# A change to a kernel

A Trainium2 kernel in Tile. Each change is traced through the code before it is run; then its result is given, and at the end why.

## The inputs

From the reference program:

~~~python
D_MODEL = 1024
BATCH = 1
SEQ = 512
DEPTH = 2
N_MIXERS = 2
N_SSD = (DEPTH + 1) // 2
N_GMLP = DEPTH // 2
SSD_EXPAND = 2
SSD_INNER = SSD_EXPAND * D_MODEL
SSD_HEADDIM = 64
SSD_HEADS = SSD_INNER // SSD_HEADDIM
SSD_GROUPS = 8
SSD_STATE = 128
SSD_CONV_DIM = SSD_INNER + 2 * SSD_GROUPS * SSD_STATE
SSD_IN_DIM = 2 * SSD_INNER + 2 * SSD_GROUPS * SSD_STATE + SSD_HEADS
CONV_K = 4
CHUNK = 128
DT_MIN = 0.001
DT_MAX = 0.1
GMLP_INNER = 2 * D_MODEL
GMLP_GROUPS = 16
GMLP_GROUP_DIM = GMLP_INNER // GMLP_GROUPS
GMLP_CHUNK = 128
FFN_DIM = int(math.ceil((8 * D_MODEL / 3) / 256) * 256)
PLE_DIM = 256
RMS_EPS = 1e-6
LN_EPS = 1e-5
kernel_name = 'hybrid_ssd_gmlp_trunk'
_first_inputs = setup_inputs
_narrow_inputs = setup_inputs
~~~

## The kernel

This version passes the check below.

~~~python
from contextlib import ExitStack
import concourse.bass as bass
import concourse.tile as tile
from concourse import mybir
from concourse.masks import make_identity
from concourse._compat import with_exitstack
F32 = mybir.dt.float32
F32R = mybir.dt.float32r
AF = mybir.ActivationFunctionType
ALU = mybir.AluOpType
P = 128
S = 512
DM = 1024
KD = DM // P
FF = 2816
NCH = 4
SI = 2048
RMS_EPS = 1e-6
LN_EPS = 1e-5
PRI = 400
def f32(ap):
    return ap.bitcast(F32)
class Weights:
    def __init__(self, tc, raw_pool, hl_pool, ahead=2):
        self.tc, self.nc, self.raw_pool, self.hl_pool, self.ahead = tc, tc.nc, raw_pool, hl_pool, ahead
        self.raws, self.units = [], []
        self.loaded = self.split = self.taken = 0
        self.tiles = {}
    def add(self, dmas, views):
        r = len(self.raws)
        self.raws.append([dmas, None])
        for v in views:
            self.units.append((r, v))
    def _load(self, r):
        while self.loaded <= min(r, len(self.raws) - 1):
            raw = self.raw_pool.tile([P, 2048], F32, tag="wraw", name=f"wraw{self.loaded}")
            for dst, src in self.raws[self.loaded][0]:
                self.nc.sync.dma_start(out=dst(raw), in_=src)
            self.raws[self.loaded][1] = raw
            self.loaded += 1
    def _split(self, i):
        nc = self.nc
        while self.split <= min(i, len(self.units) - 1):
            n = self.split
            r, view = self.units[n]
            self._load(r + 1)
            src = view(self.raws[r][1])
            a, b = src.shape[1], src.shape[2]
            hi = self.hl_pool.tile([P, 1024], F32R, tag="whi", name=f"whi{n}")
            lo = self.hl_pool.tile([P, 1024], F32R, tag="wlo", name=f"wlo{n}")
            hi = hi[:, : a * b].rearrange("p (a b) -> p a b", b=b)
            lo = lo[:, : a * b].rearrange("p (a b) -> p a b", b=b)
            nc.scalar.activation(hi, src, AF.Copy)
            (nc.vector if n > 1 else nc.gpsimd).tensor_tensor(lo, src, f32(hi), op=ALU.subtract)
            self.tiles[n] = (hi, lo)
            self.split += 1
    def get(self, n=1, ahead=None):
        i = self.taken
        with self.tc.high_priority(offset=min(PRI, 50 * i)):
            self._split(i + max(n, self.ahead) if ahead is None else i + n - 1 + ahead)
        self.taken += n
        return [self.tiles.pop(i + j) for j in range(n)]
@with_exitstack
def trunk(ctx: ExitStack, tc: tile.TileContext, x, p, norm_mix, norm_ffn, ssd_w_in, ssd_conv_w,
          ssd_conv_b, ssd_dt_bias, ssd_a_log, ssd_d, ssd_norm_w, ssd_w_out, gmlp_w_in, gmlp_b_in,
          gmlp_ln_w, gmlp_ln_b, gmlp_w_s, gmlp_b_s, gmlp_w_out, ffn_w_gate, ffn_w_up, ffn_w_down,
          ple_w_proj, ple_norm, ple_gate_norm, ple_w_gate, final_norm, out):
    nc = tc.nc
    act = nc.scalar.activation
    tt = nc.vector.tensor_tensor
    stt = nc.vector.scalar_tensor_tensor
    mm = nc.tensor.matmul
    cp = ctx.enter_context(tc.tile_pool(name="cp", bufs=1))
    hp = ctx.enter_context(tc.tile_pool(name="hp", bufs=1))
    raw_pool = ctx.enter_context(tc.tile_pool(name="wr", bufs=2))
    hl_pool = ctx.enter_context(tc.tile_pool(name="wh", bufs=3))
    wk = ctx.enter_context(tc.tile_pool(name="wk", bufs=1))
    psp = ctx.enter_context(tc.tile_pool(name="psp", bufs=8, space=bass.MemoryType.PSUM))
    names = iter(range(10**6))
    BUFS = {"zs": 4, "acc": 2, "xsT": 4, "BT": 1, "CT": 2, "Btok": 1, "xdt": 2, "xdd": 1,
            "prev": 1, "x3": 1, "csb": 2, "lm": 2, "cbm": 1, "yt": 1, "u": 2, "sq": 2, "rs": 2}
    def work(tag, dt=F32):
        return wk.tile([P, S], dt, tag=tag, name=f"{tag}_{next(names)}", bufs=BUFS[tag])
    def slot(tag, dt=F32):
        return hp.tile([P, S], dt, tag=tag, name=f"{tag}_{next(names)}")
    sets = ["x", "g"]
    def xslot(k):
        return slot(f"{sets[0]}h{k}", F32R), slot(f"{sets[0]}l{k}", F32R)
    def gslot(k):
        return slot(f"{sets[1]}h{k}", F32R), slot(f"{sets[1]}l{k}", F32R)
    def bank():
        return psp.tile([P, S], F32, tag="ps", name=f"ps_{next(names)}")
    W = Weights(tc, raw_pool, hl_pool)
    def add_cols(src, col, kb, cols, units=None):
        v = src.rearrange("(k p) n -> p k n", p=P)
        W.add([(lambda t, kb=kb, cols=cols: t[:, : kb * cols].rearrange("p (k n) -> p k n", n=cols),
                v[:, :, col : col + cols])],
              [lambda t, kb=kb, cols=cols, m=m: t[:, : kb * cols].rearrange("p (k n) -> p k n", n=cols)
               [:, :, m * P : (m + 1) * P] for m in range(cols // P)])
    def add_proj(i):
        v = ple_w_proj[i].rearrange("(k p) n -> p k n", p=P)
        W.add([(lambda t: t.rearrange("p (k n) -> p k n", n=DM), v)],
              [lambda t, m=m: t.rearrange("p (k n) -> p k n", n=DM)[:, :, m * S : (m + 1) * S] for m in range(2)])
    def add_rows(src, row, kb):
        v = src[row * P : (row + kb) * P].rearrange("(k p) n -> p k n", p=P)
        W.add([(lambda t: t.rearrange("p (k n) -> p k n", n=DM), v)],
              [lambda t, m=m: t.rearrange("p (k n) -> p k n", n=DM)[:, :, m * S : (m + 1) * S] for m in range(2)])
    def add_halves(src, col, n):
        for j in range(n):
            for h2 in range(2):
                v = src[h2 * S : (h2 + 1) * S, col + j * S : col + (j + 1) * S]
                W.add([(lambda t: t.rearrange("p (k n) -> p k n", n=S), v.rearrange("(k p) n -> p k n", p=P))],
                      [lambda t, m=m: t.rearrange("p (k n) -> p k n", n=S)[:, 2 * m : 2 * m + 2] for m in range(2)])
    w_in0 = ssd_w_in[0]
    w_in0v = w_in0.rearrange("(k p) n -> p k n", p=P)
    def add_ffn(i):
        for part in FFN_PARTS:
            for j in range(part[0], part[1], 2):
                if i and j == 8:
                    add_proj(1)
                add_cols(ffn_w_gate[i], j * P, KD, 256)
                add_cols(ffn_w_up[i], j * P, KD, 256)
            kb = part[1] - part[0]
            for m in range(4):
                add_cols(ffn_w_down[i][part[0] * P : part[1] * P], m * 256, kb, 256)
    FFN_PARTS = ((0, 8), (8, 16), (16, 22))
    def add_dt():
        v128 = lambda t: t[:, :1024].rearrange("p (k n) -> p k n", n=P)
        W.add([(lambda t: v128(t)[:, :, :32], w_in0v[:, :, 6144:6176]),
               (lambda t: v128(t)[:, :, 32:], w_in0v[:, :, 6048:6144])], [v128])
    def add_group(g):
        W.add([(lambda t: t.rearrange("p (k n) -> p k n", n=256)[:, :, :P], w_in0v[:, :, 4096 + g * P : 4096 + (g + 1) * P]),
               (lambda t: t.rearrange("p (k n) -> p k n", n=256)[:, :, P:], w_in0v[:, :, 5120 + g * P : 5120 + (g + 1) * P])],
              [lambda t, m=m: t.rearrange("p (k n) -> p k n", n=256)[:, :, m * P : (m + 1) * P] for m in range(2)])
        if g == 5:
            for m in range(4):
                add_cols(ssd_w_out[0][0:1024], m * 256, 8, 256)
        if g == 0:
            add_dt()
        add_cols(w_in0, 2048 + g * 256, KD, 256)
        add_cols(w_in0, g * 256, KD, 256)
    for g in range(8):
        add_group(g)
    for m in range(4):
        add_cols(ssd_w_out[0][1024:1792], m * 256, 6, 256)
    add_proj(0)
    add_rows(ssd_w_out[0], 14, 2)
    add_ffn(0)
    for m in range(4):
        add_cols(ple_w_gate[0], m * 256, KD, 256)
    add_halves(gmlp_w_in[0], 2048, 4)
    for half in range(2):
        for j in range(4):
            add_cols(gmlp_w_in[0], half * 1024 + j * 256, KD, 256)
        for m in range(4):
            add_cols(gmlp_w_out[0][half * 1024 : (half + 1) * 1024], m * 256, 8, 256)
    add_ffn(1)
    add_halves(ple_w_gate[1], 0, 2)
    ident = cp.tile([P, P], F32, name="ident")
    make_identity(nc, ident)
    ones = cp.tile([P, P], F32, name="ones")
    nc.vector.memset(ones, 1.0)
    ones_r = cp.tile([P, P], F32R, name="ones_r")
    nc.vector.tensor_copy(ones_r, ones)
    U = cp.tile([P, P], F32, name="U")
    nc.gpsimd.memset(U, 1.0)
    nc.gpsimd.affine_select(out=U, in_=U, pattern=[[1, P]], compare_op=ALU.is_ge, fill=0.0, base=0, channel_multiplier=-1)
    Lm = cp.tile([P, P], F32, name="Lm")
    nc.gpsimd.memset(Lm, 1.0)
    nc.gpsimd.affine_select(out=Lm, in_=Lm, pattern=[[-1, P]], compare_op=ALU.is_gt, fill=0.0, base=0, channel_multiplier=1)
    eps6 = cp.tile([P, 1], F32, name="eps6")
    nc.vector.memset(eps6, RMS_EPS)
    eps5 = cp.tile([P, 1], F32, name="eps5")
    nc.vector.memset(eps5, LN_EPS)
    rowN, rowA, rowB, rowC = work("csb")[:, :P], work("Btok")[:, :P], work("cbm")[:, :P], work("prev")[:, :P]
    nc.scalar.dma_start(out=rowN[:16], in_=norm_mix.rearrange("i (b q) -> (i b) q", q=P))
    x_tok = []
    for c in range(NCH):
        a, b = slot(f"gh{2 * c}"), slot(f"gh{2 * c + 1}")
        nc.sync.dma_start(out=a, in_=x[0, c * P : (c + 1) * P, :S])
        nc.sync.dma_start(out=b, in_=x[0, c * P : (c + 1) * P, S:])
        x_tok.append((a, b))
    W._load(0)
    q = nc.sync
    q.dma_start(out=rowA, in_=ssd_conv_w[0].rearrange("j (b q) -> (j b) q", q=P))
    nc.vector.memset(rowB[:32], 0.0)
    for dst, src in (((16, 32), norm_ffn.rearrange("i (b q) -> (i b) q", q=P)),
                     ((32, 64), ssd_conv_b[0].rearrange("(b q) -> b q", q=P)),
                     ((64, 80), ssd_norm_w[0].rearrange("(b q) -> b q", q=P)),
                     ((80, 96), ple_norm.rearrange("i (b q) -> (i b) q", q=P)),
                     ((112, 128), ple_gate_norm.rearrange("i (b q) -> (i b) q", q=P))):
        q.dma_start(out=rowB[dst[0] : dst[1]], in_=src)
    d2 = cp.tile([P, 2], F32, name="d2")
    q.dma_start(out=d2[96:112], in_=ssd_d[0].rearrange("(b h) -> b h", h=2))
    nc.vector.tensor_copy(rowB[96:112].rearrange("b (h e) -> b h e", e=64),
                          d2[96:112].unsqueeze(2).to_broadcast([16, 2, 64]))
    dtb = cp.tile([P, 32], F32, name="dtb")
    q.dma_start(out=dtb, in_=ssd_dt_bias.partition_broadcast(P).rearrange("q o h -> q (o h)"))
    for dst, src in (((0, 8), final_norm.rearrange("(b q) -> b q", q=P)),
                     ((8, 24), gmlp_b_in[0, 0:2048].rearrange("(b q) -> b q", q=P)),
                     ((24, 40), gmlp_ln_w[0].rearrange("(b q) -> b q", q=P)),
                     ((40, 56), gmlp_ln_b[0].rearrange("(b q) -> b q", q=P))):
        q.dma_start(out=rowC[dst[0] : dst[1]], in_=src)
    p_tok = [None, None]
    def load_p(i, t):
        for j in range(2):
            nc.gpsimd.dma_start(
                out=t[j].rearrange("q (c d) -> q c d", d=256),
                in_=p[i, 0, j * 256 : (j + 1) * 256].rearrange("(c q) d -> q c d", q=P))
        p_tok[i] = t
    def tr(ps, src):
        nc.tensor.transpose(ps, src, ident)
    pcols = cp.tile([P, 4, P], F32, name="pcols")
    def mm3(ps, wh, wl, xh, xl, start, stop):
        mm(ps, wh, xh, start=start, stop=False)
        mm(ps, wh, xl, start=False, stop=False)
        mm(ps, wl, xh, start=False, stop=stop)
    def split(src, hi, lo):
        act(hi, src, AF.Copy)
        tt(lo, src, f32(hi), op=ALU.subtract)
    def stat(accum, eps, tag="BT"):
        hi, lo = work(tag, F32R), work("rs", F32R)
        split(accum, hi, lo)
        ps = bank()
        mm(ps, ones_r, lo, start=True, stop=False)
        mm(ps, ones_r, hi, start=False, stop=True)
        rs = work("rs")
        act(rs, ps, AF.Sqrt, bias=eps)
        nc.vector.reciprocal(rs, rs)
        return rs
    def rstd_tok(accum, eps=eps6):
        t = wk.tile([P, NCH, 2], F32, tag="rt", name=f"rt_{next(names)}", bufs=4)
        ps = bank()
        for c in range(NCH):
            mm(ps[:, 2 * c : 2 * c + 2], accum[:, c * P : (c + 1) * P], ones[:, :2], start=True, stop=True)
        flat = t.rearrange("q c o -> q (c o)")
        act(flat, ps[:, : 2 * NCH], AF.Sqrt, bias=eps)
        nc.vector.reciprocal(flat, flat)
        return t
    def on_rows(t, copy=nc.scalar.copy):
        ps = bank()
        for c in range(NCH):
            tr(ps[:, c * P : (c + 1) * P], t[:, c, 0:1].to_broadcast([P, P]))
        rs = work("rs")
        copy(rs, ps)
        return rs
    def embed_p(i, spare):
        for kb in range(2):
            ps = bank()
            for c in range(NCH):
                tr(ps[:, c * P : (c + 1) * P], p_tok[i][c // 2][:, (c % 2) * 256 + kb * P : (c % 2) * 256 + (kb + 1) * P])
            t = work("acc")
            nc.vector.tensor_copy(t, ps)
            split(t, *spare[kb])
    def ple_embed(i, spare):
        (ph, pl) = zip(*spare)
        E, accum = [], None
        for m2 in range(2):
            (wh, wl), = W.get()
            for mi in range(4):
                m = m2 * 4 + mi
                ps = bank()
                for k in range(2):
                    mm3(ps, wh[:, k, mi * P : (mi + 1) * P], wl[:, k, mi * P : (mi + 1) * P], ph[k], pl[k], k == 0, k == 1)
                e = slot(f"e{m}")
                nc.vector.tensor_scalar_mul(e, ps, pcol(80 + i * 8 + m))
                if accum is None:
                    accum = work("yt")
                    act(accum, ps, AF.Square, scale=1.0 / 32)
                else:
                    sq = work("sq")
                    act(sq, ps, AF.Square, scale=1.0 / 32)
                    nc.gpsimd.tensor_tensor(accum, accum, sq, op=ALU.add)
                E.append(e)
        def finish():
            rs = stat(accum, eps6)
            for m in range(8):
                nc.gpsimd.tensor_tensor(E[m], E[m], rs, op=ALU.mult)
            yield
        return E, finish()
    def sq_accum(src, accum, k, scale=1.0 / 32):
        sq = work("sq")
        act(sq, src, AF.Square, scale=scale)
        if accum is None:
            return sq
        nc.gpsimd.tensor_tensor(sq, sq, accum, op=ALU.add)
        return sq
    def pcol(n):
        return pcols[:, 1, n : n + 1]
    def pcolC(n):
        return pcols[:, 2, n : n + 1]
    def pcolN(n):
        return pcols[:, 3, n : n + 1]
    def to_columns(j, rows, n):
        ps = bank()
        nc.tensor.transpose(ps[:, :n], rows[:n], ident[:n, :n])
        nc.vector.tensor_copy(pcols[:, j, :n], ps[:, :n])
    H = [None] * KD
    Xh, Xl = [None] * KD, [None] * KD
    ss = cp.tile([P, NCH], F32, name="ss")
    ss2 = cp.tile([P, NCH, 2], F32, name="ss2")
    rtok = cp.tile([P, NCH, 1], F32, name="rtok")
    to_columns(3, rowN, 16)
    xT = [bank() for _ in range(KD - 1)]
    def tr_x(ps, k, c):
        tr(ps[:, c * P : (c + 1) * P], x_tok[c][k // 4][:, (k % 4) * P : (k % 4 + 1) * P])
    for c in range(NCH):
        one = slice(c, c + 1)
        stt(slot("e6"), x_tok[c][0], 1.0 / DM, x_tok[c][0], op0=ALU.mult, op1=ALU.mult, accum_out=ss2[:, c, 0:1])
        act(slot("e7"), x_tok[c][1], AF.Square, scale=1.0 / 32, accum_out=ss2[:, c, 1:2])
        tt(ss[:, one], ss2[:, c, 0:1], ss2[:, c, 1:2], op=ALU.add)
        act(rtok[:, c], ss[:, one], AF.Sqrt, bias=eps6)
        nc.vector.reciprocal(rtok[:, c], rtok[:, c])
        for k in range(KD - 1):
            tr_x(xT[k], k, c)
    rs = on_rows(rtok, nc.vector.tensor_copy)
    for k in range(KD):
        if k == KD - 1:
            xT.append(bank())
            for c in range(NCH):
                tr_x(xT[k], k, c)
        t = work("acc")
        stt(t, xT[k], pcolN(k), rs, op0=ALU.mult, op1=ALU.mult)
        Xh[k], Xl[k] = xslot(k)
        act(Xh[k], t, AF.Copy)
        (nc.gpsimd if k % 2 else nc.vector).tensor_tensor(Xl[k], t, f32(Xh[k]), op=ALU.subtract)
        H[k] = slot(f"h{k}")
        act(H[k], xT[k], AF.Copy)
    class Norm:
        def __init__(self, col, swap=False):
            self.col, self.accum, self.tok, self.rs = col, None, None, None
            if swap:
                nonlocal Xh, Xl
                Xh, Xl = [None] * KD, [None] * KD
                sets.reverse()
        def block(self, k):
            w = self.col(k)
            Xh[k], Xl[k] = xslot(k)
            act(Xh[k], H[k], AF.Identity, scale=w)
            stt(Xl[k], H[k], w, f32(Xh[k]), op0=ALU.mult, op1=ALU.subtract)
            self.accum = sq_accum(H[k], self.accum, k)
        def rstd(self):
            if self.rs is None:
                self.rs = stat(self.accum, eps6)
            return self.rs
    def gemm(n, KB, hi, lo, evac, outer=0, tick=None, ahead=None):
        m = 0
        while m < n:
            cnt = outer if m == 0 and outer > 1 else 1
            us = W.get(cnt, ahead)
            pss = [bank() for _ in range(cnt)]
            for k in range(KB):
                if tick is not None and k % (KB // 2 // cnt) == 0:
                    tick()
                for (wh, wl), ps in zip(us, pss):
                    mm3(ps, wh[:, k], wl[:, k], hi[k], lo[k], k == 0, k == KB - 1)
            for ps in pss:
                evac(m, ps)
                m += 1
    def conv_silu(b, ps, dst):
        a = work("acc")
        act(a, ps, AF.Identity, scale=pcols[:, 0, 96 + b : 97 + b], bias=pcol(32 + b))
        for j in (2, 1, 0):
            d = 3 - j
            stt(a[:, d:], ps[:, : S - d], pcols[:, 0, j * 32 + b : j * 32 + b + 1], a[:, d:], op0=ALU.mult, op1=ALU.add)
        act(dst, a, AF.Silu)
    GH, GL = [None] * KD, [None] * KD
    grp = {}
    def in_proj(g):
        d = {"xs": [], "zs": []}
        grp[g] = d
        def bc(m, ps):
            t = work("CT" if m else "BT")
            conv_silu((24 if m else 16) + g, ps, t)
            d["C" if m else "B"] = t
        def xs(m, ps):
            t = work("xsT")
            conv_silu(2 * g + m, ps, t)
            d["xs"].append(t)
        def z(m, ps):
            t = work("zs")
            act(t, ps, AF.Silu)
            d["zs"].append(t)
        return bc, xs, z
    def hb(t, g, c0, c1):
        return t[:, c0:c1, 4 * g : 4 * g + 4].unsqueeze(3).to_broadcast([P, c1 - c0, 4, 64])
    def v3(t):
        return t.rearrange("q (h e) -> q h e", e=64)
    def v4(t):
        return t.rearrange("q (c h e) -> q c h e", h=4, e=64)
    def hc(t, g, c, n=64):
        return t[:, c, 4 * g : 4 * g + 4].unsqueeze(2).to_broadcast([P, 4, n])
    def ssd(g):
        d = grp.pop(g)
        BT, CT, xsT, zs = d["B"], d["C"], d["xs"], d["zs"]
        sl = [slice(c * P, (c + 1) * P) for c in range(NCH)]
        segs, csbs = {}, {}
        def load(c):
            csbs[c] = work("csb")
            nc.gpsimd.dma_start(out=csbs[c].rearrange("q (h l) -> q h l", l=P),
                                in_=cs_dram[c, 4 * g : 4 * g + 4].partition_broadcast(P))
        def seg(c):
            csb = csbs.pop(c)
            for hh in range(4):
                o = csb[:, hh * P : (hh + 1) * P]
                nc.vector.tensor_scalar(o, o, cs[:, c, 4 * g + hh : 4 * g + hh + 1], 0.0, op0=ALU.subtract, op1=ALU.min)
            lm = work("lm")
            act(lm, csb, AF.Exp)
            l3 = lm.rearrange("q (h l) -> q h l", l=P)
            tt(l3, l3, cbm[:, sl[c]].unsqueeze(1).to_broadcast([P, 4, P]), op=ALU.mult)
            segs[c] = lm
        def y(c, yt):
            lm = segs.pop(c)
            psy = bank()
            for hh in range(4):
                mm(psy[:, hh * 64 : (hh + 1) * 64], lm[:, hh * P : (hh + 1) * P],
                   xdt[c // 2][:, (c % 2) * 256 + hh * 64 : (c % 2) * 256 + (hh + 1) * 64], start=True, stop=True)
            if c == 0:
                nc.vector.tensor_copy(yt, psy[:, :256])
            else:
                mm(psy[:, 256:], CT[:, sl[c]], prev[c - 1], start=True, stop=True)
                tt(v3(yt), v3(psy[:, 256:]), hc(ecs, g, c), op=ALU.mult)
                tt(yt, yt, psy[:, :256], op=ALU.add)
        us = []
        def tail(c2, yt):
            ps = bank()
            for cc in range(2):
                for b in range(2):
                    tr(ps[:, b * 256 + cc * P : b * 256 + (cc + 1) * P], yt[:, cc * 256 + b * P : cc * 256 + (b + 1) * P])
            for b in range(2):
                if c2 == 0:
                    us.append(work("u"))
                o = us[b][:, c2 * 256 : (c2 + 1) * 256]
                stt(o, xsT[b][:, c2 * 256 : (c2 + 1) * 256], pcol(96 + 2 * g + b), ps[:, b * 256 : (b + 1) * 256],
                    op0=ALU.mult, op1=ALU.add)
                tt(o, o, zs[b][:, c2 * 256 : (c2 + 1) * 256], op=ALU.mult)
        load(0)
        load(1)
        yield 2
        ps = bank()
        for c in range(NCH):
            mm(ps[:, sl[c]], BT[:, sl[c]], CT[:, sl[c]], start=True, stop=True)
        cbm = work("cbm")
        tt(cbm.rearrange("q (c l) -> q c l", l=P), ps.rearrange("q (c l) -> q c l", l=P),
           U.unsqueeze(1).to_broadcast([P, NCH, P]), op=ALU.mult)
        ps = bank()
        for c in range(NCH):
            tr(ps[:, sl[c]], BT[:, sl[c]])
        Btok = work("Btok")
        act(Btok, ps, AF.Copy)
        xdt = []
        for c2 in range(2):
            ps = bank()
            for cc in range(2):
                for b in range(2):
                    tr(ps[:, cc * 256 + b * P : cc * 256 + (b + 1) * P], xsT[b][:, sl[2 * c2 + cc]])
            t = work("xdt")
            tt(v4(t), v4(ps), hb(dt, g, 2 * c2, 2 * c2 + 2), op=ALU.mult)
            xdt.append(t)
        x01, p01, x3 = work("xdd"), work("prev"), work("x3")
        nc.gpsimd.tensor_tensor(v4(x01), v4(xdt[0]), hb(dec, g, 0, 2), op=ALU.mult)
        nc.gpsimd.tensor_tensor(v3(x3[:, :256]), v3(xdt[1][:, :256]), hc(dec, g, 2), op=ALU.mult)
        xdd = [x01[:, :256], x01[:, 256:], x3[:, :256]]
        prev = [p01[:, :256], p01[:, 256:], x3[:, 256:]]
        seg(0)
        load(2)
        seg(1)
        load(3)
        yield 3
        pst = [bank(), bank()]
        for c in range(3):
            mm(pst[c // 2][:, (c % 2) * 256 : (c % 2 + 1) * 256], Btok[:, sl[c]], xdd[c], start=True, stop=True)
        nc.vector.tensor_copy(prev[0], pst[0][:, :256])
        for c in (1, 2):
            nc.gpsimd.tensor_tensor(v3(prev[c]), v3(prev[c - 1]), hc(cd, g, c), op=ALU.mult)
            tt(prev[c], prev[c], pst[c // 2][:, (c % 2) * 256 : (c % 2 + 1) * 256], op=ALU.add)
        yield 1
        yt = work("yt")
        y(0, yt[:, :256])
        seg(2)
        yield 2
        y(1, yt[:, 256:])
        seg(3)
        yield 2
        tail(0, yt)
        yt = work("yt")
        y(2, yt[:, :256])
        yield 2
        y(3, yt[:, 256:])
        yield 2
        tail(1, yt)
        accum = sq_accum(us[1], sq_accum(us[0], None, 0, scale=1.0 / 16), 1, scale=1.0 / 16)
        yield 4
        rs = stat(accum, eps5, "sq")
        for b in range(2):
            k = 2 * (g % 4) + b
            GH[k], GL[k] = gslot(k)
            stt(us[b], us[b], pcol(64 + 2 * g + b), rs, op0=ALU.mult, op1=ALU.mult)
            split(us[b], GH[k], GL[k])
    def add_h(m, ps):
        tt(H[m], H[m], ps, op=ALU.add)
    bc, xs, z = in_proj(0)
    def first_bc(m, ps):
        if m == 0:
            to_columns(0, rowA, P)
            to_columns(1, rowB, P)
            to_columns(2, rowC, 56)
        bc(m, ps)
    gemm(2, KD, Xh, Xl, first_bc, outer=2, ahead=0)
    alog = work("Btok")[:, :32]
    q.dma_start(out=alog, in_=ssd_a_log.partition_broadcast(P).rearrange("q o h -> q (o h)"))
    dtT = work("lm")
    gemm(1, KD, Xh, Xl, lambda m, ps: nc.vector.tensor_copy(dtT[:32], ps[:32]))
    gemm(1, KD, Xh, Xl, xs)
    ps_dt = bank()
    for c in range(NCH):
        nc.tensor.transpose(ps_dt[:, c * 32 : (c + 1) * 32], dtT[:32, c * P : (c + 1) * P], ident[:32, :32])
    def ct(name):
        return cp.tile([P, NCH, 32], F32, name=name)
    tmp = work("xdd").rearrange("q (n c h) -> q n c h", c=NCH, h=32)
    v, e_, s_, s2 = (tmp[:, n] for n in range(4))
    dt, da = ct("dt"), ct("da")
    tt(v, ps_dt[:, :P].rearrange("q (c h) -> q c h", h=32), dtb.unsqueeze(1).to_broadcast([P, NCH, 32]), op=ALU.add)
    act(s_, v, AF.Abs)
    act(e_, s_, AF.Exp, scale=-1.0)
    nc.vector.tensor_scalar_add(s_, e_, 2.0)
    nc.vector.reciprocal(s_, s_)
    tt(s_, s_, e_, op=ALU.mult)
    tt(s2, s_, s_, op=ALU.mult)
    nc.vector.tensor_scalar_mul(dt, s2, 2.0 / 17)
    for n in (15, 13, 11, 9, 7, 5, 3, 1):
        stt(dt, dt, 2.0 / n, s_ if n == 1 else s2, op0=ALU.add, op1=ALU.mult)
    stt(dt, v, 0.0, dt, op0=ALU.max, op1=ALU.add)
    act(alog, alog, AF.Exp)
    stt(da, dt, -1.0, alog.unsqueeze(1).to_broadcast([P, NCH, 32]), op0=ALU.mult, op1=ALU.mult)
    cs, ecs, dec, cd = ct("cs"), ct("ecs"), ct("dec"), ct("cd")
    cs_dram = ctx.enter_context(tc.tile_pool(name="dr", bufs=1, space=bass.MemoryType.DRAM)).tile([NCH, 32, P], F32, name="cs_dram")
    def decays():
        ps = bank()
        flat = [t.rearrange("q c h -> q (c h)") for t in (da, cs, ecs, dec, cd)]
        for j, mat in enumerate((U, Lm, ones)):
            mm(ps[:, j * P : (j + 1) * P], mat, flat[0], start=True, stop=True)
        nc.vector.tensor_copy(flat[1], ps[:, :P])
        for j in range(3):
            act(flat[2 + j], ps[:, j * P : (j + 1) * P], AF.Exp)
    def spread():
        ps = bank()
        for c in range(NCH):
            nc.tensor.transpose(ps[:32, c * P : (c + 1) * P], cs[:, c], ident)
        csT = work("lm")
        nc.vector.tensor_copy(csT[:32], ps[:32])
        nc.sync.dma_start(out=cs_dram.rearrange("c h l -> h c l"), in_=csT[:32].rearrange("h (c l) -> h c l", l=P))
    load_p(0, [slot("e6"), slot("e7")])
    gemm(1, KD, Xh, Xl, lambda m, ps: xs(1, ps))
    gemm(1, KD, Xh, Xl, lambda m, ps: z(0, ps))
    later = [lambda: None, decays]
    gemm(1, KD, Xh, Xl, lambda m, ps: z(1, ps), tick=lambda: later.pop(0)())
    running = []
    def tick():
        for r in list(running):
            r[0] -= 1
            if r[0] == 0:
                r[0] = next(r[1], None)
                if r[0] is None:
                    running.remove(r)
    begin = {0: 14, 1: 12, 7: 6}
    now = [0]
    def tock():
        for g in list(grp):
            if 12 * g + begin.get(g, 8) == now[0]:
                running.append([1, ssd(g)])
        now[0] += 1
        tick()
    now[0] = 12
    for g in range(1, 8):
        bc, xs, z = in_proj(g)
        for b, evac in enumerate((bc, bc, xs, xs, z, z)):
            gemm(1, KD, Xh, Xl, lambda m, ps: evac(b % 2, ps), tick=tock)
            if g == 1 and b == 0:
                spread()
            if g == 5 and b == 1:
                gemm(8, 8, GH, GL, add_h)
    spare = [xslot(k) for k in range(2)]
    embed_p(0, spare)
    gemm(8, 6, GH, GL, add_h, outer=2, tick=tick)
    while running:
        tick()
    E, finish_e = ple_embed(0, spare)
    assert not running
    nf = Norm(lambda k: pcol(16 + k))
    for m2 in range(2):
        (wh, wl), = W.get()
        pss = [bank() for _ in range(4)]
        for mi, ps in enumerate(pss):
            sl = slice(mi * P, (mi + 1) * P)
            for k in range(2):
                mm3(ps, wh[:, k, sl], wl[:, k, sl], GH[6 + k], GL[6 + k], k == 0, k == 1)
        for mi, ps in enumerate(pss):
            add_h(4 * m2 + mi, ps)
            nf.block(4 * m2 + mi)
    def ffn(norm, after, early):
        for pi, (b0, b1) in enumerate(FFN_PARTS):
            for j in range(b0, b1, 2):
                if norm.rs is not None:
                    next(early, None)
                gate = [None, None]
                def on_gate(m, ps):
                    rs = norm.rstd()
                    a = work("acc")
                    tt(a, ps, rs, op=ALU.mult)
                    s = work("zs")
                    act(s, a, AF.Silu)
                    nc.gpsimd.tensor_tensor(s, s, rs, op=ALU.mult)
                    gate[m] = s
                def on_up(m, ps):
                    k = j - b0 + m
                    t = work("xsT")
                    tt(t, ps, gate[m], op=ALU.mult)
                    GH[k], GL[k] = gslot(k)
                    split(t, GH[k], GL[k])
                gemm(2, KD, Xh, Xl, on_gate, outer=2 if j == 0 else 0)
                gemm(2, KD, Xh, Xl, on_up)
            def on_down(m, ps, last=pi == 2):
                add_h(m, ps)
                if last:
                    after(m)
            gemm(8, b1 - b0, GH, GL, on_down, outer=2)
    def ple_gate(norm, xh, xl, E, after):
        def on(m, ps):
            a = work("acc")
            tt(a, ps, norm.rstd(), op=ALU.mult)
            s = work("zs")
            act(s, a, AF.Sigmoid)
            nc.gpsimd.tensor_tensor(s, s, E[m], op=ALU.mult)
            tt(H[m], H[m], s, op=ALU.add)
            after(m)
        gemm(8, KD, xh, xl, on, outer=2)
    npg = Norm(lambda k: pcol(112 + k))
    ws_raw = [work("xdt"), work("xdt"), work("xdd"), work("x3")]
    bsb = [work("prev"), work("CT"), work("lm"), work("lm")]
    wsT = [work("csb"), work("csb"), work("cbm"), work("Btok")]
    binb = []
    for j in range(4):
        nc.gpsimd.dma_start(out=ws_raw[j].rearrange("t (g s) -> t g s", s=P), in_=gmlp_w_s[0, 4 * j : 4 * j + 4].rearrange("g t s -> t g s"))
        nc.gpsimd.dma_start(out=bsb[j].rearrange("q (g t) -> q g t", t=P),
                            in_=gmlp_b_s[0, 4 * j : 4 * j + 4].partition_broadcast(P))
    def spatial():
        next(finish_e)
        yield
        for j in range(4):
            ps = bank()
            for gg in range(4):
                tr(ps[:, gg * P : (gg + 1) * P], ws_raw[j][:, gg * P : (gg + 1) * P])
            tt(wsT[j].rearrange("s (g t) -> s g t", t=P), ps.rearrange("s (g t) -> s g t", t=P),
               U.unsqueeze(1).to_broadcast([P, 4, P]), op=ALU.mult)
        yield
        for j in range(4):
            ps = bank()
            mm(ps, ones, wsT[j], start=True, stop=True)
            for gg in range(4):
                sl = slice(gg * P, (gg + 1) * P)
                stt(bsb[j][:, sl], ps[:, sl], pcolC(40 + 4 * j + gg), bsb[j][:, sl], op0=ALU.mult, op1=ALU.add)
        for j, tag in enumerate(("xdt", "xdt", "xdd", "x3")):
            binb.append(work(tag))
            nc.gpsimd.dma_start(out=binb[j], in_=gmlp_b_in[0, 2048 + j * S : 2048 + (j + 1) * S].partition_broadcast(P))
        yield
    ffn(nf, npg.block, early=spatial())
    xh, xl = Xh, Xl
    nm1 = Norm(lambda k: pcolN(8 + k), swap=True)
    ple_gate(npg, xh, xl, E, nm1.block)
    V = [[None] * 4 for _ in range(NCH)]
    stats = cp.tile([P, NCH, 4, 6], F32, name="stats")
    mv = cp.tile([P, NCH, 2], F32, name="mv")
    for n in range(4):
        pss = [bank() for _ in range(NCH)]
        for kk in range(4):
            (wh, wl), = W.get()
            if n == 0 and kk == 3:
                nm1.tok = rstd_tok(nm1.accum)
            for k2 in range(2):
                k = 2 * kk + k2
                for c in range(NCH):
                    sl = slice(c * P, (c + 1) * P)
                    mm3(pss[c], Xh[k][:, sl], Xl[k][:, sl], wh[:, k2], wl[:, k2], k == 0, k == KD - 1)
        rs = nm1.rstd()
        for c in range(NCH):
            t = work("acc")
            stt(t, pss[c], nm1.tok[:, c, 0:1], binb[n], op0=ALU.mult, op1=ALU.add)
            V[c][n] = slot(f"e{4 * n + c}") if n < 2 else work("zs" if n == 2 else "xsT")
            act(V[c][n], t, AF.Gelu)
            nc.vector.bn_stats(stats[:, c, n], V[c][n])
    for c in range(NCH):
        nc.vector.bn_aggr(mv[:, c], stats[:, c].rearrange("q a b -> q (a b)"))
    sd = cp.tile([P, NCH], F32, name="sd")
    act(sd, mv[:, :, 1], AF.Sqrt, bias=eps5)
    nc.vector.reciprocal(sd, sd)
    for n in range(4):
        for c in range(NCH):
            nc.vector.tensor_scalar(V[c][n], V[c][n], mv[:, c, 0:1], sd[:, c : c + 1], op0=ALU.subtract, op1=ALU.mult)
    nf1 = Norm(lambda k: pcol(24 + k))
    for half in range(2):
        us = []
        def on_u(m, ps):
            a = work("acc")
            tt(a, ps, rs, op=ALU.mult)
            us.append(work("u"))
            act(us[-1], a, AF.Gelu, bias=pcolC(8 + half * 8 + m))
            if m:
                mix(m - 1)
        def mix(m):
            g = half * 8 + m
            j, gg = g // 4, g % 4
            uu = us[m]
            pm = bank()
            for c in range(NCH):
                mm(pm[:, c * P : (c + 1) * P], V[c][j][:, gg * P : (gg + 1) * P], wsT[j][:, gg * P : (gg + 1) * P], start=True, stop=True)
            mx = work("BT" if m % 2 else "CT")
            stt(mx.rearrange("d (c t) -> d c t", t=P), pm.rearrange("d (c t) -> d c t", t=P), pcolC(24 + g),
                bsb[j][:, gg * P : (gg + 1) * P].unsqueeze(1).to_broadcast([P, NCH, P]), op0=ALU.mult, op1=ALU.add)
            nc.gpsimd.tensor_tensor(mx, mx, uu, op=ALU.mult)
            GH[m], GL[m] = gslot(m)
            split(mx, GH[m], GL[m])
        gemm(8, KD, Xh, Xl, on_u)
        mix(7)
        def on_out(m, ps):
            add_h(m, ps)
            if half:
                nf1.block(m)
        gemm(8, 8, GH, GL, on_out, outer=2)
    we = [work("prev"), work("xdd")]
    wf = [work("csb"), work("csb")]
    for nt in range(2):
        nc.gpsimd.dma_start(out=we[nt], in_=ple_norm[1, nt * S : (nt + 1) * S].partition_broadcast(P))
        nc.gpsimd.dma_start(out=wf[nt], in_=final_norm[nt * S : (nt + 1) * S].partition_broadcast(P))
    E = [[slot(f"e{2 * c + nt}") for nt in range(2)] for c in range(NCH)]
    sums = cp.tile([P, 2, NCH, 3], F32, name="sums")
    rte = cp.tile([P, NCH], F32, name="rte")
    rtf = cp.tile([P, NCH], F32, name="rtf")
    def rms_tok(dst, n, c0=0, c1=NCH):
        tt(dst[:, c0:c1], sums[:, n, c0:c1, 0], sums[:, n, c0:c1, 1], op=ALU.add)
        act(dst[:, c0:c1], dst[:, c0:c1], AF.Sqrt, bias=eps6)
        nc.vector.reciprocal(dst[:, c0:c1], dst[:, c0:c1])
    def embed_tok():
        (ph, pl) = zip(*spare)
        for nt in range(2):
            (wh, wl), = W.get()
            for c in range(NCH):
                sl = slice(c * P, (c + 1) * P)
                ps = bank()
                for k in range(2):
                    mm3(ps, ph[k][:, sl], pl[k][:, sl], wh[:, k], wl[:, k], k == 0, k == 1)
                nc.vector.tensor_copy(E[c][nt], ps)
                act(work("sq"), ps, AF.Square, scale=1.0 / 32, accum_out=sums[:, 0, c, nt : nt + 1])
    def embed_finish():
        rms_tok(rte, 0)
        for c in range(NCH):
            for nt in range(2):
                stt(E[c][nt], E[c][nt], rte[:, c : c + 1], we[nt], op0=ALU.mult, op1=ALU.mult)
    npg1 = Norm(lambda k: pcol(120 + k))
    spare = [(work("lm", F32R), work("xdt", F32R)) for _ in range(2)]
    def embed():
        load_p(1, [work("cbm"), work("Btok")])
        yield
        embed_p(1, spare)
        yield
        yield
        embed_tok()
        yield
        embed_finish()
        yield
    ffn(nf1, npg1.block, embed())
    h_tok = [[slot(f"xh{2 * c + nt}") for nt in range(2)] for c in range(NCH)]
    def transpose_h(nt):
        for c in range(NCH):
            ps = bank()
            for kk in range(4):
                tr(ps[:, kk * P : (kk + 1) * P], H[4 * nt + kk][:, c * P : (c + 1) * P])
            act(h_tok[c][nt], ps, AF.Copy)
    def on_gate_tok(c, nt, ps, o, n, last):
        g = work("zs")[:, :n]
        act(g, ps[:, o : o + n], AF.Sigmoid, scale=rtok2[:, c, 0:1])
        if last:
            act(rte[:, :1], g[:, :1], AF.Sqrt)
        ge = work("xsT")[:, :n]
        h = h_tok[c][nt][:, o : o + n]
        tt(ge, g, E[c][nt][:, o : o + n], op=ALU.mult)
        tt(h, h, ge, op=ALU.add)
        dst = sums[:, 1, c, nt : nt + 1]
        if nt and (c == 2 or last):
            stt(work("sq")[:, :n], h, 1.0 / DM, h, op0=ALU.mult, op1=ALU.mult, accum_out=dst)
        else:
            act(work("sq")[:, :n], h, AF.Square, scale=1.0 / 32, accum_out=dst)
        nc.gpsimd.tensor_tensor(h, h, wf[nt][:, o : o + n], op=ALU.mult)
    def norm_out(c0, c1):
        rms_tok(rtf, 1, c0, c1)
        for c in range(c0, c1):
            for n in range(2):
                o = slot(f"xl{2 * c + n}")
                if n and c == 3:
                    act(o, h_tok[c][n], AF.Identity, scale=rtf[:, c : c + 1])
                else:
                    nc.vector.tensor_scalar_mul(o, h_tok[c][n], rtf[:, c : c + 1])
                nc.sync.dma_start(out=out[0, c * P : (c + 1) * P, n * S : (n + 1) * S], in_=o)
    for nt in range(2):
        parts = [(c, 0, S) for c in range(NCH)]
        if nt:
            parts[-1:] = [(NCH - 1, 0, 256), (NCH - 1, 256, 256)]
        pss = [bank() for _ in parts]
        def products(i, kk, wh, wl):
            c, o, n = parts[i]
            sl, cols = slice(c * P, (c + 1) * P), slice(o, o + n)
            for k2 in range(2):
                k = 2 * kk + k2
                mm3(pss[i][:, cols], Xh[k][:, sl], Xl[k][:, sl], wh[:, k2, cols], wl[:, k2, cols], k == 0, k == KD - 1)
        first = 1 if nt else 4
        for kk in range(first):
            (wh, wl), = W.get()
            for i in range(len(parts)):
                products(i, kk, wh, wl)
        if nt == 0:
            rtok2 = rstd_tok(npg1.accum)
            transpose_h(0)
            transpose_h(1)
        us = W.get(4 - first) if nt else []
        for i, (c, o, n) in enumerate(parts):
            for kk, (wh, wl) in enumerate(us, first):
                products(i, kk, wh, wl)
            on_gate_tok(c, nt, pss[i], o, n, o > 0)
            if nt and c == 1:
                norm_out(0, 2)
            if nt and c == 3 and o == 0:
                s3 = sums[:, 1, 3]
                tt(s3[:, 0:1], s3[:, 0:1], s3[:, 1:2], op=ALU.add)
    norm_out(2, 3)
    norm_out(3, 4)
_INS = ['x', 'p', 'norm_mix', 'norm_ffn', 'ssd_w_in', 'ssd_conv_w', 'ssd_conv_b', 'ssd_dt_bias',
        'ssd_a_log', 'ssd_d', 'ssd_norm_w', 'ssd_w_out', 'gmlp_w_in', 'gmlp_b_in', 'gmlp_ln_w',
        'gmlp_ln_b', 'gmlp_w_s', 'gmlp_b_s', 'gmlp_w_out', 'ffn_w_gate', 'ffn_w_up', 'ffn_w_down',
        'ple_w_proj', 'ple_norm', 'ple_gate_norm', 'ple_w_gate', 'final_norm']
_OUTS = [((1, 512, 1024), 'float32')]
def kernel(**inputs):
    import numpy as _np
    import concourse.bacc as _bacc
    import concourse.tile as _tile
    from concourse import mybir as _mybir
    from concourse.bass_utils import run_bass_kernel_spmd as _run
    nc = _bacc.Bacc("TRN2", target_bir_lowering=False, num_devices=1)
    arrays, args = {}, []
    for name in _INS:
        a = _np.ascontiguousarray(inputs[name])
        arrays[f"in_{name}_dram"] = a
        args.append(nc.dram_tensor(f"in_{name}_dram", a.shape, _mybir.dt.from_np(a.dtype), kind="ExternalInput").ap())
    for i, (shape, dtype) in enumerate(_OUTS):
        dt = _mybir.dt.from_np(_np.dtype(dtype))
        args.append(nc.dram_tensor(f"out_{i}_dram", shape, dt, kind="ExternalOutput").ap())
    with _tile.TileContext(nc) as tc:
        trunk(tc, *args)
    r = _run(nc, [arrays], core_ids=[0])
    got = tuple(r.results[0][f"out_{i}_dram"] for i in range(len(_OUTS)))
    return got[0]
~~~

## The check

Each version is built for the chip and then run in the instruction-level simulator with its race detector on. The run must end, and the outputs must be finite and agree with the reference within bounds. A version can fail by a data race, a semaphore race, a deadlock, NaN or inf, wrong values, a read of memory that it has not written, or a refusal by the build. The simulator fills memory that was never written with NaN and refuses most reads of bytes that still belong to an earlier tile. Tile gives a tile its slot at its first write; tiles of one tag take their slots in the order in which the code first writes them, while other ready work may be reordered; a deadlock over slots is found when the kernel is built. The race detector takes semaphore waits and drains, with what follows from them, as order. Queue order serves between TensorE's matmuls and transposes, except in the row-tile case below; on another engine it does not order a compute instruction's write after an earlier compute instruction's read, whatever the distance. It also counts as data races, when nothing orders them, two engines on one PSUM bank and 32-partition quadrant, reads included; two matmuls from different row tiles of one tiling mode into one bank and quadrant; and two Pool instructions in which different Q7 cores both read or both write the same 16 partitions, the cores being counted from each operand's start partition. A wait on an engine's compute instruction covers its earlier compute instructions. Most reads of SBUF or PSUM bytes last written under another tensor's name are refused, padding included.

## Change 1, to the kernel above

~~~diff
--- before.py
+++ after.py
@@ -78,7 +78,7 @@
     psp = ctx.enter_context(tc.tile_pool(name="psp", bufs=8, space=bass.MemoryType.PSUM))
     names = iter(range(10**6))
     BUFS = {"zs": 4, "acc": 2, "xsT": 4, "BT": 1, "CT": 2, "Btok": 1, "xdt": 2, "xdd": 1,
-            "prev": 1, "x3": 1, "csb": 2, "lm": 2, "cbm": 1, "yt": 1, "u": 2, "sq": 2, "rs": 2}
+            "prev": 1, "x3": 1, "csb": 4, "cbm": 1, "u": 2, "sq": 2, "rs": 2}
     def work(tag, dt=F32):
         return wk.tile([P, S], dt, tag=tag, name=f"{tag}_{next(names)}", bufs=BUFS[tag])
     def slot(tag, dt=F32):
@@ -165,7 +165,7 @@
     U = cp.tile([P, P], F32, name="U")
     nc.gpsimd.memset(U, 1.0)
     nc.gpsimd.affine_select(out=U, in_=U, pattern=[[1, P]], compare_op=ALU.is_ge, fill=0.0, base=0, channel_multiplier=-1)
-    Lm = cp.tile([P, P], F32, name="Lm")
+    Lm = work("x3")[:, :P]
     nc.gpsimd.memset(Lm, 1.0)
     nc.gpsimd.affine_select(out=Lm, in_=Lm, pattern=[[-1, P]], compare_op=ALU.is_gt, fill=0.0, base=0, channel_multiplier=1)
     eps6 = cp.tile([P, 1], F32, name="eps6")
@@ -265,7 +265,7 @@
                 e = slot(f"e{m}")
                 nc.vector.tensor_scalar_mul(e, ps, pcol(80 + i * 8 + m))
                 if accum is None:
-                    accum = work("yt")
+                    accum = work("cbm")
                     act(accum, ps, AF.Square, scale=1.0 / 32)
                 else:
                     sq = work("sq")
@@ -394,49 +394,48 @@
         d = grp.pop(g)
         BT, CT, xsT, zs = d["B"], d["C"], d["xs"], d["zs"]
         sl = [slice(c * P, (c + 1) * P) for c in range(NCH)]
-        segs, csbs = {}, {}
+        lm, cte = [], [None]
         def load(c):
-            csbs[c] = work("csb")
-            nc.gpsimd.dma_start(out=csbs[c].rearrange("q (h l) -> q h l", l=P),
-                                in_=cs_dram[c, 4 * g : 4 * g + 4].partition_broadcast(P))
+            lm.append(work("csb"))
+            nc.gpsimd.dma_start(out=lm[c].rearrange("q (h l) -> q h l", l=P),
+                                in_=cs_dram[0, c, 4 * g : 4 * g + 4].partition_broadcast(P))
+            if c:
+                cte.append(slot(f"e{c}"))
+                nc.gpsimd.dma_start(out=cte[c].rearrange("q (h l) -> q h l", l=P),
+                                    in_=cs_dram[1, c, 4 * g : 4 * g + 4].partition_broadcast(P))
         def seg(c):
-            csb = csbs.pop(c)
             for hh in range(4):
-                o = csb[:, hh * P : (hh + 1) * P]
+                o = lm[c][:, hh * P : (hh + 1) * P]
                 nc.vector.tensor_scalar(o, o, cs[:, c, 4 * g + hh : 4 * g + hh + 1], 0.0, op0=ALU.subtract, op1=ALU.min)
-            lm = work("lm")
-            act(lm, csb, AF.Exp)
-            l3 = lm.rearrange("q (h l) -> q h l", l=P)
-            tt(l3, l3, cbm[:, sl[c]].unsqueeze(1).to_broadcast([P, 4, P]), op=ALU.mult)
-            segs[c] = lm
-        def y(c, yt):
-            lm = segs.pop(c)
-            psy = bank()
-            for hh in range(4):
-                mm(psy[:, hh * 64 : (hh + 1) * 64], lm[:, hh * P : (hh + 1) * P],
-                   xdt[c // 2][:, (c % 2) * 256 + hh * 64 : (c % 2) * 256 + (hh + 1) * 64], start=True, stop=True)
-            if c == 0:
-                nc.vector.tensor_copy(yt, psy[:, :256])
-            else:
-                mm(psy[:, 256:], CT[:, sl[c]], prev[c - 1], start=True, stop=True)
-                tt(v3(yt), v3(psy[:, 256:]), hc(ecs, g, c), op=ALU.mult)
-                tt(yt, yt, psy[:, :256], op=ALU.add)
-        us = []
-        def tail(c2, yt):
-            ps = bank()
-            for cc in range(2):
-                for b in range(2):
-                    tr(ps[:, b * 256 + cc * P : b * 256 + (cc + 1) * P], yt[:, cc * 256 + b * P : cc * 256 + (b + 1) * P])
+            act(lm[c], lm[c], AF.Exp)
+        def heads(t):
+            return t.rearrange("q (h l) -> q h l", l=P)
+        def y(c):
+            c2, cc = c // 2, c % 2
+            if cc == 0:
+                psy.append(bank())
+            for b in range(2):
+                o = slice(b * 256 + cc * P, b * 256 + (cc + 1) * P)
+                for h2 in range(2):
+                    hh = 2 * b + h2
+                    half, l, f = slice(h2 * 64, (h2 + 1) * 64), slice(hh * P, (hh + 1) * P), slice(hh * 64, (hh + 1) * 64)
+                    mm(psy[c2][half, o], xdt[c2][:, cc * 256 :][:, f], lm[c][:, l], start=True, stop=c == 0)
+                    if c:
+                        mm(psy[c2][half, o], prev[c - 1][:, f], cte[c][:, l], start=False, stop=True)
+        us, psy = [], []
+        def tail(c2):
+            cols = slice(c2 * 256, (c2 + 1) * 256)
             for b in range(2):
                 if c2 == 0:
                     us.append(work("u"))
-                o = us[b][:, c2 * 256 : (c2 + 1) * 256]
-                stt(o, xsT[b][:, c2 * 256 : (c2 + 1) * 256], pcol(96 + 2 * g + b), ps[:, b * 256 : (b + 1) * 256],
-                    op0=ALU.mult, op1=ALU.add)
-                tt(o, o, zs[b][:, c2 * 256 : (c2 + 1) * 256], op=ALU.mult)
-        load(0)
-        load(1)
-        yield 2
+                o = us[b][:, cols]
+                stt(o, xsT[b][:, cols], pcol(96 + 2 * g + b), psy[c2][:, b * 256 : (b + 1) * 256], op0=ALU.mult, op1=ALU.add)
+                tt(o, o, zs[b][:, cols], op=ALU.mult)
+        for c in range(NCH):
+            load(c)
+        yield 3
+        for c in range(NCH):
+            seg(c)
         ps = bank()
         for c in range(NCH):
             mm(ps[:, sl[c]], BT[:, sl[c]], CT[:, sl[c]], start=True, stop=True)
@@ -462,10 +461,10 @@
         nc.gpsimd.tensor_tensor(v3(x3[:, :256]), v3(xdt[1][:, :256]), hc(dec, g, 2), op=ALU.mult)
         xdd = [x01[:, :256], x01[:, 256:], x3[:, :256]]
         prev = [p01[:, :256], p01[:, 256:], x3[:, 256:]]
-        seg(0)
-        load(2)
-        seg(1)
-        load(3)
+        for c in range(NCH):
+            tt(heads(lm[c]), heads(lm[c]), cbm[:, sl[c]].unsqueeze(1).to_broadcast([P, 4, P]), op=ALU.mult)
+            if c:
+                nc.gpsimd.tensor_tensor(heads(cte[c]), heads(cte[c]), CT[:, sl[c]].unsqueeze(1).to_broadcast([P, 4, P]), op=ALU.mult)
         yield 3
         pst = [bank(), bank()]
         for c in range(3):
@@ -474,23 +473,16 @@
         for c in (1, 2):
             nc.gpsimd.tensor_tensor(v3(prev[c]), v3(prev[c - 1]), hc(cd, g, c), op=ALU.mult)
             tt(prev[c], prev[c], pst[c // 2][:, (c % 2) * 256 : (c % 2 + 1) * 256], op=ALU.add)
-        yield 1
-        yt = work("yt")
-        y(0, yt[:, :256])
-        seg(2)
         yield 2
-        y(1, yt[:, 256:])
-        seg(3)
+        y(0)
+        y(1)
+        tail(0)
         yield 2
-        tail(0, yt)
-        yt = work("yt")
-        y(2, yt[:, :256])
-        yield 2
-        y(3, yt[:, 256:])
-        yield 2
-        tail(1, yt)
+        y(2)
+        y(3)
+        tail(1)
         accum = sq_accum(us[1], sq_accum(us[0], None, 0, scale=1.0 / 16), 1, scale=1.0 / 16)
-        yield 4
+        yield 6
         rs = stat(accum, eps5, "sq")
         for b in range(2):
             k = 2 * (g % 4) + b
@@ -509,7 +501,7 @@
     gemm(2, KD, Xh, Xl, first_bc, outer=2, ahead=0)
     alog = work("Btok")[:, :32]
     q.dma_start(out=alog, in_=ssd_a_log.partition_broadcast(P).rearrange("q o h -> q (o h)"))
-    dtT = work("lm")
+    dtT = work("csb")
     gemm(1, KD, Xh, Xl, lambda m, ps: nc.vector.tensor_copy(dtT[:32], ps[:32]))
     gemm(1, KD, Xh, Xl, xs)
     ps_dt = bank()
@@ -534,7 +526,7 @@
     act(alog, alog, AF.Exp)
     stt(da, dt, -1.0, alog.unsqueeze(1).to_broadcast([P, NCH, 32]), op0=ALU.mult, op1=ALU.mult)
     cs, ecs, dec, cd = ct("cs"), ct("ecs"), ct("dec"), ct("cd")
-    cs_dram = ctx.enter_context(tc.tile_pool(name="dr", bufs=1, space=bass.MemoryType.DRAM)).tile([NCH, 32, P], F32, name="cs_dram")
+    cs_dram = ctx.enter_context(tc.tile_pool(name="dr", bufs=1, space=bass.MemoryType.DRAM)).tile([2, NCH, 32, P], F32, name="cs_dram")
     def decays():
         ps = bank()
         flat = [t.rearrange("q c h -> q (c h)") for t in (da, cs, ecs, dec, cd)]
@@ -544,17 +536,18 @@
         for j in range(3):
             act(flat[2 + j], ps[:, j * P : (j + 1) * P], AF.Exp)
     def spread():
-        ps = bank()
-        for c in range(NCH):
-            nc.tensor.transpose(ps[:32, c * P : (c + 1) * P], cs[:, c], ident)
-        csT = work("lm")
-        nc.vector.tensor_copy(csT[:32], ps[:32])
-        nc.sync.dma_start(out=cs_dram.rearrange("c h l -> h c l"), in_=csT[:32].rearrange("h (c l) -> h c l", l=P))
+        for j, t in enumerate((cs, ecs)):
+            ps = bank()
+            for c in range(NCH):
+                nc.tensor.transpose(ps[:32, c * P : (c + 1) * P], t[:, c], ident)
+            csT = work("csb")
+            nc.vector.tensor_copy(csT[:32], ps[:32])
+            nc.sync.dma_start(out=cs_dram[j].rearrange("c h l -> h c l"), in_=csT[:32].rearrange("h (c l) -> h c l", l=P))
     load_p(0, [slot("e6"), slot("e7")])
     gemm(1, KD, Xh, Xl, lambda m, ps: xs(1, ps))
     gemm(1, KD, Xh, Xl, lambda m, ps: z(0, ps))
-    later = [lambda: None, decays]
-    gemm(1, KD, Xh, Xl, lambda m, ps: z(1, ps), tick=lambda: later.pop(0)())
+    gemm(1, KD, Xh, Xl, lambda m, ps: z(1, ps))
+    decays()
     running = []
     def tick():
         for r in list(running):
@@ -563,11 +556,11 @@
                 r[0] = next(r[1], None)
                 if r[0] is None:
                     running.remove(r)
-    begin = {0: 14, 1: 12, 7: 6}
+    begin = {0: 15, 1: 12, 7: 7}
     now = [0]
     def tock():
         for g in list(grp):
-            if 12 * g + begin.get(g, 8) == now[0]:
+            if 12 * g + begin.get(g, 10) == now[0]:
                 running.append([1, ssd(g)])
         now[0] += 1
         tick()
@@ -637,7 +630,7 @@
         gemm(8, KD, xh, xl, on, outer=2)
     npg = Norm(lambda k: pcol(112 + k))
     ws_raw = [work("xdt"), work("xdt"), work("xdd"), work("x3")]
-    bsb = [work("prev"), work("CT"), work("lm"), work("lm")]
+    bsb = [work("prev"), work("CT"), work("csb"), work("csb")]
     wsT = [work("csb"), work("csb"), work("cbm"), work("Btok")]
     binb = []
     for j in range(4):
@@ -757,7 +750,7 @@
             for nt in range(2):
                 stt(E[c][nt], E[c][nt], rte[:, c : c + 1], we[nt], op0=ALU.mult, op1=ALU.mult)
     npg1 = Norm(lambda k: pcol(120 + k))
-    spare = [(work("lm", F32R), work("xdt", F32R)) for _ in range(2)]
+    spare = [(work("csb", F32R), work("xdt", F32R)) for _ in range(2)]
     def embed():
         load_p(1, [work("cbm"), work("Btok")])
         yield
~~~

### Trace

1. The hunks, in order.
- `BUFS`: `lm` (2) and `yt` (1) go, and `csb` rises from 2 to 4.
- `Lm` moves from pool `cp` to tag `x3`.
- The `ple_embed` accumulator moves from `yt` to `cbm`.
- `ssd`: decay tiles are built in place in `csb`. New `cte` tiles sit in hp tags `e1..e3`. `y` writes transposed 64-partition halves of a `psy` bank, and the transposes in `tail` go.
- The yields become 3, 3, 2, 2, 6.
- `dtT` moves to `csb`. `cs_dram` becomes [2, 4, 32, 128]. `spread` writes `cs` and `ecs`. `decays()` follows its gemm. `begin` changes.
- `bsb` and `spare` take `csb` in place of `lm`.

2. Names and space. Are `lm` or `yt` still passed to `work`? Every former use (`dtT`, `csT`, `bsb`, `spare`, the accumulator, `ssd`) is edited, so there is no missing key. The work pool loses three 2 KiB tiles and gains two. `cp` loses `Lm`. `e1..e3` already exist for `E`. Space shrinks.

3. Value of `y`. The old product was lm.T @ xdt, [l, e]. The new one is `mm(psy[c2][half, o], xdt[c2][:, cc * 256 :][:, f], lm[c][:, l], ...)`, with lhsT [128, 64] and rhs [128, 128], so out is [64 e, 128 l]. For b=1, h2=1, hh is 3, f is 192:256, output partitions are 64:128 and columns 256+cc*128. Feature hh*64+e equals b*128+h2*64+e, which is the row of `xsT[b]`. `tail` reads `psy[c2][:, b * 256 : (b + 1) * 256]` against `xsT[b][:, cols]`, so layouts agree.

4. Inter-chunk term. The old code scaled CT.T @ prev by `ecs[l, h]` after the product. The new code scales CT's column l by `ecs` before it, from `cs_dram[1, c, 4g:4g+4]` broadcast over partitions, and `prev[c - 1][:, f]` picks the same head. The sums are equal. `spread` fills plane 0 with `cs` and plane 1 with `ecs`, through the same transposes.

5. Accumulation bits. Does a `start=True` wipe an open group? The PSUM page of the Trainium skill says that it clears bits over the whole bank on the quadrants written. For c=1 the order is start mm, closing mm, then the next half. Each group's second matmul follows its first directly, so no group is open when another start lands on those quadrants. Cleared bits leave finished data in place.

6. Row tiles. K is 128 in all these products, so only the column tile differs (0 or 64). Outputs start at partition 0 or 64, both legal. The row-tile conflict needs different row tiles, which do not occur. `tail` runs after y(0), y(1), when 2 halves × 4 column blocks have been written, so no PSUM byte is read unwritten. Its `stt` has one PSUM input.

7. Tick schedule. A one-unit gemm with KB=8 ticks at k=0 and k=4. With start T, work falls at T, T+3, T+6, T+8, T+10 and T+16. Starts are 15, 24, 34, 46, 58, 70, 82, 91. `spread` comes after tick 13, before tick 15, so `cs_dram` is written before any load.

8. Are list entries present? For g=2, T=34 is b=5, k=0: B, C and both xs exist. For g=7, T=91 is b=3, k=4: C exists, but the second xs does not. The list is the same object, and its first index is at T+3=94, after b=3 ended. zs is indexed at 99, after 96.

9. GH readiness. Group 3 ends at 62, and the gemm after g=5, b=1 starts at 64. Group 6 ends at 98. The final gemm(8, 6) ticks at every k of its double unit: 96, 97, 98 at k=2, so `GH[4]` is set before k=4. Group 7 ends at 107, before that gemm's 18 ticks end at 113.

10. `csb` over groups. Group 0's lm[0], lm[1] die at 23 and lm[2], lm[3] at 25. Group 1 loads all four at 24, a tick early. Is that a slot cycle? Its load(2) waits for y(2) of group 0. That needs xdt, prev, lm and cte, all written by instructions emitted by tick 21, and a PSUM bank. None of them waits for group 1's load, and `csb` first-write order is kept, so the wait ends. The same holds for `e2`, `e3`, and for group 6 (92) against group 7 (91). Groups 1 to 2 meet at 34, where the older generator runs first.

11. `BT`, one buffer. Group 1's B is evacuated after tick 13, and group 0's last BT read is at 18. That evacuation holds one `acc` slot. C and xs pass through the other, and group 0's step at 18 needs neither B of group 1 nor `acc`. For later groups T+3 = 12g+13 is the k=4 tick before the next B evacuation. For g=1, the read at 27 follows B of group 2 after 25, with the same harmless wait.

12. Other tags. CT now dies at T+3. xdt lives T+3 to T+10: 18–25, then from 27. x3 matches that, and its earlier `Lm` is last read in `decays()`, before tick 12. `u`: 23–31, then 32; group 6 90–98, group 7 from 99. `sq` holds the accumulator from T+10 to T+16, and the next group's arrives later (25–31, then 34). xsT and zs die at T+10, before group g+2's writes.

13. Early and late `csb`. rowN, dtT and two csT fill four slots, all released before or without the loads. Later come two bsb, then wsT[0], wsT[1]; all four live in the mixing. wf and spare come after that and take four freed slots. `cbm`: the embed accumulator is last read in `next(finish_e)`, emitted before wsT[2] is written.

14. Engine legality and order. The Pool multiplies touch `cte` and `CT`, both SBUF, at partition 0. `seg` and the `Exp` act in place elementwise, across engines whose dependence Tile tracks. The DRAM tile's writes on sync and reads on gpsimd are one tracked tile.

15. Weighing. No value, coverage or ordering fault appears. The riskiest new access is the early group-1 load into `csb`/`e2`/`e3` while group 0 still owes y(2), closed by `mm(psy[c2][half, o], prev[c - 1][:, f], cte[c][:, l], ...)` needing only earlier-emitted producers. The forecast is a pass, with a small remaining chance of a slot deadlock.

Verdict before the run: it passes the check (chance of passing: 83 in 100).

### Result

The version passed the check.

## Why change 1 passed

A near version produced NaN or inf:

~~~text
NonfiniteError: cs_dram_479 has 65536 nan elements, 100%
~~~

From that version to this one (the hunks that bear on the fault; 8 others are left out):

~~~diff
--- before.py
+++ after.py
@@ -395,47 +395,46 @@
         BT, CT, xsT, zs = d["B"], d["C"], d["xs"], d["zs"]
         sl = [slice(c * P, (c + 1) * P) for c in range(NCH)]
-        segs, csbs = {}, {}
+        lm, cte = [], [None]
         def load(c):
-            csbs[c] = work("csb")
-            nc.gpsimd.dma_start(out=csbs[c].rearrange("q (h l) -> q h l", l=P),
-                                in_=cs_dram[c, 4 * g : 4 * g + 4].partition_broadcast(P))
+            lm.append(work("csb"))
+            nc.gpsimd.dma_start(out=lm[c].rearrange("q (h l) -> q h l", l=P),
+                                in_=cs_dram[0, c, 4 * g : 4 * g + 4].partition_broadcast(P))
+            if c:
+                cte.append(slot(f"e{c}"))
+                nc.gpsimd.dma_start(out=cte[c].rearrange("q (h l) -> q h l", l=P),
+                                    in_=cs_dram[1, c, 4 * g : 4 * g + 4].partition_broadcast(P))
         def seg(c):
-            csb = csbs.pop(c)
             for hh in range(4):
-                o = csb[:, hh * P : (hh + 1) * P]
+                o = lm[c][:, hh * P : (hh + 1) * P]
                 nc.vector.tensor_scalar(o, o, cs[:, c, 4 * g + hh : 4 * g + hh + 1], 0.0, op0=ALU.subtract, op1=ALU.min)
-            lm = work("lm")
-            act(lm, csb, AF.Exp)
-            l3 = lm.rearrange("q (h l) -> q h l", l=P)
-            tt(l3, l3, cbm[:, sl[c]].unsqueeze(1).to_broadcast([P, 4, P]), op=ALU.mult)
-            segs[c] = lm
-        def y(c, yt):
-            lm = segs.pop(c)
-            psy = bank()
-            for hh in range(4):
-                mm(psy[:, hh * 64 : (hh + 1) * 64], lm[:, hh * P : (hh + 1) * P],
-                   xdt[c // 2][:, (c % 2) * 256 + hh * 64 : (c % 2) * 256 + (hh + 1) * 64], start=True, stop=True)
-            if c == 0:
-                nc.vector.tensor_copy(yt, psy[:, :256])
-            else:
-                mm(psy[:, 256:], CT[:, sl[c]], prev[c - 1], start=True, stop=True)
-                tt(v3(yt), v3(psy[:, 256:]), hc(ecs, g, c), op=ALU.mult)
-                tt(yt, yt, psy[:, :256], op=ALU.add)
-        us = []
-        def tail(c2, yt):
-            ps = bank()
-            for cc in range(2):
-                for b in range(2):
-                    tr(ps[:, b * 256 + cc * P : b * 256 + (cc + 1) * P], yt[:, cc * 256 + b * P : cc * 256 + (b + 1) * P])
+            act(lm[c], lm[c], AF.Exp)
+        def heads(t):
+            return t.rearrange("q (h l) -> q h l", l=P)
+        def y(c):
+            c2, cc = c // 2, c % 2
+            if cc == 0:
+                psy.append(bank())
+            for b in range(2):
+                o = slice(b * 256 + cc * P, b * 256 + (cc + 1) * P)
+                for h2 in range(2):
+                    hh = 2 * b + h2
+                    half, l, f = slice(h2 * 64, (h2 + 1) * 64), slice(hh * P, (hh + 1) * P), slice(hh * 64, (hh + 1) * 64)
+                    mm(psy[c2][half, o], xdt[c2][:, cc * 256 :][:, f], lm[c][:, l], start=True, stop=c == 0)
+                    if c:
+                        mm(psy[c2][half, o], prev[c - 1][:, f], cte[c][:, l], start=False, stop=True)
+        us, psy = [], []
+        def tail(c2):
+            cols = slice(c2 * 256, (c2 + 1) * 256)
             for b in range(2):
                 if c2 == 0:
                     us.append(work("u"))
-                o = us[b][:, c2 * 256 : (c2 + 1) * 256]
-                stt(o, xsT[b][:, c2 * 256 : (c2 + 1) * 256], pcol(96 + 2 * g + b), ps[:, b * 256 : (b + 1) * 256],
-                    op0=ALU.mult, op1=ALU.add)
-                tt(o, o, zs[b][:, c2 * 256 : (c2 + 1) * 256], op=ALU.mult)
-        load(0)
-        load(1)
-        yield 2
+                o = us[b][:, cols]
+                stt(o, xsT[b][:, cols], pcol(96 + 2 * g + b), psy[c2][:, b * 256 : (b + 1) * 256], op0=ALU.mult, op1=ALU.add)
+                tt(o, o, zs[b][:, cols], op=ALU.mult)
+        for c in range(NCH):
+            load(c)
+        yield 3
+        for c in range(NCH):
+            seg(c)
         ps = bank()
         for c in range(NCH):
@@ -535,5 +527,5 @@
     stt(da, dt, -1.0, alog.unsqueeze(1).to_broadcast([P, NCH, 32]), op0=ALU.mult, op1=ALU.mult)
     cs, ecs, dec, cd = ct("cs"), ct("ecs"), ct("dec"), ct("cd")
-    cs_dram = ctx.enter_context(tc.tile_pool(name="dr", bufs=1, space=bass.MemoryType.DRAM)).tile([NCH, 32, P], F32, name="cs_dram")
+    cs_dram = ctx.enter_context(tc.tile_pool(name="dr", bufs=1, space=bass.MemoryType.DRAM)).tile([2, NCH, 32, P], F32, name="cs_dram")
     def decays():
         ps = bank()
@@ -545,15 +537,16 @@
             act(flat[2 + j], ps[:, j * P : (j + 1) * P], AF.Exp)
     def spread():
-        ps = bank()
-        for c in range(NCH):
-            nc.tensor.transpose(ps[:32, c * P : (c + 1) * P], cs[:, c], ident)
-        csT = work("lm")
-        nc.vector.tensor_copy(csT[:32], ps[:32])
-        nc.sync.dma_start(out=cs_dram.rearrange("c h l -> h c l"), in_=csT[:32].rearrange("h (c l) -> h c l", l=P))
+        for j, t in enumerate((cs, ecs)):
+            ps = bank()
+            for c in range(NCH):
+                nc.tensor.transpose(ps[:32, c * P : (c + 1) * P], t[:, c], ident)
+            csT = work("csb")
+            nc.vector.tensor_copy(csT[:32], ps[:32])
+            nc.sync.dma_start(out=cs_dram[j].rearrange("c h l -> h c l"), in_=csT[:32].rearrange("h (c l) -> h c l", l=P))
     load_p(0, [slot("e6"), slot("e7")])
     gemm(1, KD, Xh, Xl, lambda m, ps: xs(1, ps))
     gemm(1, KD, Xh, Xl, lambda m, ps: z(0, ps))
-    later = [lambda: None, decays]
-    gemm(1, KD, Xh, Xl, lambda m, ps: z(1, ps), tick=lambda: later.pop(0)())
+    gemm(1, KD, Xh, Xl, lambda m, ps: z(1, ps))
+    decays()
     running = []
     def tick():
@@ -564,9 +557,9 @@
                 if r[0] is None:
                     running.remove(r)
-    begin = {0: 13, 1: 10, 7: 6}
+    begin = {0: 15, 1: 12, 7: 7}
     now = [0]
     def tock():
         for g in list(grp):
-            if 12 * g + begin.get(g, 8) == now[0]:
+            if 12 * g + begin.get(g, 10) == now[0]:
                 running.append([1, ssd(g)])
         now[0] += 1
~~~

Every group-0 load reads `cs_dram`, which `spread()` fills once, after the first gemm of g=1. That gemm ticks twice, at `now[0]` 12 and 13. The near version's `begin = {0: 13, 1: 10, 7: 6}` starts `ssd(0)` on tick 13, and `tock` steps a new generator in the same call. So `load(0)` and `load(1)` stand in the program ahead of `spread()`. Tile orders a read after writes already traced; a write traced later cannot feed it.

The message, `cs_dram_479 has 65536 nan elements, 100%`, fits one load whose source is wholly unwritten: `cs_dram[c, 4 * g : 4 * g + 4].partition_broadcast(P)` reads 128 × 4 × 128 = 65536 elements.

In this version `{0: 15, 1: 12, 7: 7}` holds the start until tick 15, the second tick of the next gemm. `spread()` has by then written planes 0 and 1 of `cs_dram`, so all seven loads follow it. The kernel before the change was protected by 14, one tick after the near version's 13.

The rule, that a read needs a write earlier in the code, comes from the code and the check's NaN fill. Other changed lines were not run separately.

On a chip. No chip run of this version is shown, and a pass in the simulator leaves that open.

The trace in hindsight. Step 7 decided it: `spread` after tick 13, before tick 15, so "`cs_dram` is written before any load". That is the fault the near version shows, though step 15 ranked the early group-1 load riskier. Recounted: starts 15, 24, 34, 46, 58, 70, 82, 91; group 7 ends at 107, and the last ticked gemm makes 18 ticks, 96 to 113. Steps 10 and 11 argued that the slot waits across groups end, and step 15 kept a small chance of a deadlock; the pass settles that the build finds no deadlock there. No step rested on left-out lines.

To carry over. When a change moves the start tick of a generator that reads a scratch tensor, count the ticks by hand and check that the tensor's writer is emitted before the generator's first step.
